# A change to a kernel

A Trainium2 kernel in Tile. Each change is traced through the code before it is run; then its result is given, and at the end why.

## The inputs

From the reference program:

~~~python
D_MODEL = 2048
BATCH = 1
SEQ = 128
DEPTH = 2
DEC_BATCH = 1
DEC_SEQ = 256
PAST_LEN = 128
GRID_W = 64
D_ATT = 1024
D_HY = 1024
D_MIX = D_ATT + D_HY
HEAD_DIM = 128
N_HEADS = D_ATT // HEAD_DIM
N_KV_HEADS = 4
GROUP = N_HEADS // N_KV_HEADS
D_KV = N_KV_HEADS * HEAD_DIM
Q_BLOCK = 128
ROPE_THETA = 10000.0
ROPE_PAIRS_AXIS = HEAD_DIM // 4
SHORT_CONV = 3
POS_BANDS = 16
POS_EMB = 1 + 2 * POS_BANDS
FILT_HID = 64
DECAY_TARGET = 1e-2
FAST_DECAY_PCT = 0.3
SLOW_DECAY_PCT = 1.5
DECAY_SHIFT = 0.05
EPS = 1e-6
SPLIT_Q = D_ATT
SPLIT_K = SPLIT_Q + D_KV
SPLIT_V = SPLIT_K + D_KV
SPLIT_GA = SPLIT_V + D_ATT
SPLIT_HY = SPLIT_GA + 3 * D_HY
D_IN = SPLIT_HY + D_HY
kernel_name = "hymba_attn_hyena_prefix_dit_step"
_drawn_inputs = setup_inputs
def setup_inputs(seed: int = 0) -> dict:
    key = jax.random.key(seed)
    ks = jax.random.split(key, 26)
    def nrm(k, shape, s):
        return jax.random.normal(k, shape, jnp.float32) * s
    return {
        "x_prompt": nrm(ks[0], (BATCH, SEQ, D_MODEL), 1.0),
        "x_sample": nrm(ks[1], (DEC_BATCH, DEC_SEQ, D_MODEL), 1.0),
        "cache_k": nrm(ks[2], (DEC_BATCH, DEPTH, PAST_LEN, N_KV_HEADS, HEAD_DIM), 1.0),
        "cache_v": nrm(ks[3], (DEC_BATCH, DEPTH, PAST_LEN, N_KV_HEADS, HEAD_DIM), 1.0),
        "c": nrm(ks[4], (DEC_BATCH, D_MODEL), 1.0),
        "c_ctx": nrm(ks[5], (D_MODEL,), 1.0),
        "norm_g": 1.0 + nrm(ks[6], (DEPTH, D_MODEL), 0.1),
        "w_ada": nrm(ks[7], (DEPTH, D_MODEL, 3 * D_MODEL), 0.02),
        "b_ada": nrm(ks[8], (DEPTH, 3 * D_MODEL), 0.01),
        "w_in": nrm(ks[9], (DEPTH, D_MODEL, D_IN), D_MODEL ** -0.5),
        "q_norm_g": 1.0 + nrm(ks[10], (DEPTH, HEAD_DIM), 0.1),
        "k_norm_g": 1.0 + nrm(ks[11], (DEPTH, HEAD_DIM), 0.1),
        "conv_w": nrm(ks[12], (DEPTH, SHORT_CONV, 3 * D_HY), 0.5),
        "conv_b": nrm(ks[13], (DEPTH, 3 * D_HY), 0.02),
        "filt_w1": nrm(ks[14], (DEPTH, POS_EMB, FILT_HID), POS_EMB ** -0.5),
        "filt_b1": nrm(ks[15], (DEPTH, FILT_HID), 0.02),
        "filt_w2": nrm(ks[16], (DEPTH, FILT_HID, FILT_HID), FILT_HID ** -0.5),
        "filt_b2": nrm(ks[17], (DEPTH, FILT_HID), 0.02),
        "filt_w3": nrm(ks[18], (DEPTH, FILT_HID, 2 * D_HY), 0.02),
        "filt_freq": 1.0 + nrm(ks[19], (DEPTH, FILT_HID), 0.1),
        "hy_bias": nrm(ks[20], (DEPTH, D_HY), 0.1),
        "w_out": nrm(ks[21], (DEPTH, D_MIX, D_MODEL), D_MIX ** -0.5),
        "final_norm_g": 1.0 + nrm(ks[22], (D_MODEL,), 0.1),
    }
def setup_inputs(seed=0):
    import zlib
    import numpy as np
    out = dict(_drawn_inputs(seed))
    spreads = {}
    factors = {'cache_k': 3.094,
     'b_ada': 4.805,
     'q_norm_g': 8.0,
     'conv_b': 5.052,
     'filt_b1': 4.094,
     'filt_b2': 3.885}
    for name, (base, spread) in spreads.items():
        noise = np.random.default_rng([zlib.crc32(name.encode()), seed]).standard_normal(out[name].shape)
        drawn = base * np.exp(spread * noise) if base else spread * noise
        out[name] = __import__('jax').numpy.asarray(drawn.astype(out[name].dtype))
    for name, factor in factors.items():
        out[name] = (out[name] * factor).astype(out[name].dtype)
    return out
~~~

## The kernel

This version passes the check below.

~~~python
import math
from contextlib import ExitStack
import numpy as np
import concourse.bass as bass
import concourse.tile as tile
from concourse import mybir
from concourse._compat import with_exitstack
F32 = mybir.dt.float32
F32R = mybir.dt.float32r
AF = mybir.ActivationFunctionType
ALU = mybir.AluOpType
AX = mybir.AxisListType
PSUM = bass.MemoryType.PSUM
DRAM = bass.MemoryType.DRAM
D = 2048
KT = 16
LAT = 256
CTX = 128
T = LAT + CTX
HD = 128
EPS = 1e-6
SCALE = 1.0 / math.sqrt(HD)
GRID_W = 64
NL = 2
RAWB = 7
HIB = 4
LOB = 3
PAB = 1
HOW = 'PDPDDDPDDDGGDDDD'
SQ = 3
MAINB = 4
AH = 2
START = 'aaaaaaaaaaaaaaaaakaaaaqaaaakaaqaakaaqakq'
AB = 1
AB0 = 1
FIN = 0
EB = 0.8
W0, W1, W2, W3, W4 = 6, 8, 4, 24, 0
R_Q = [0, 0, 0, 0, 2, 2, 4, 5]
R_X0 = [5, 6] * 4
R_X1 = [5, 6] * 2 + [5] + [4, 4, 4, 3] + [2, 1, 0, 0, 1, 2, 2]
R_G = [2, 1, 1, 0, 0, 1, 3, 4, 4, 6, 6, 6, 6, 6, 5, 0]
R_O = [3] + [5] * 14 + [0]
R_1 = [0] * 12 + [4] * 21 + [1] * 14 + [6] * 5 + [0] * 20
P_0 = [1] * 6 + [0] * 19 + [1] * 6 + [0] * 33
GAP_L, GAP_P = (0, 1, 3, 7, 8, 9, 11, 12), (5, 6)
P_1 = [0] * 72
BUD = 2.0
V_C, V_BADA, V_NG, V_FG, V_CONV, V_QK, V_F = 0, 32, 128, 160, 176, 368, 624
V_W = 627
C_FL, C_IL, C_FC, C_IC, C_RC, C_RS, C_ID, C_TN = 0, 512, 768, 1024, 1280, 1408, 1664, 1792
C_W = 1795
INV2PI = 1.0 / (2.0 * math.pi)
MAGIC = 12582912.0
PI_A = 6.28125
PI_B = float(np.float32(2.0 * math.pi - 6.28125))
PI_B = float(np.frombuffer((np.frombuffer(np.float32(PI_B).tobytes(), np.uint32) & np.uint32(0xFFFFF000)).tobytes(), np.float32)[0])
PI_C = float(np.float32(2.0 * math.pi - 6.28125 - PI_B))
PI_CLAMP = 3.1415925
@with_exitstack
def step_kernel(ctx, tc, xT, vec, cst, delta, zfeat, fw, ada, wb, wc, wo, ck, cv, qk1, yT, nk, nv):
    nc = tc.nc
    pool = lambda name, bufs, **k: ctx.enter_context(tc.tile_pool(name=name, bufs=bufs, **k))
    one = pool("one", 1)
    hip = pool("hip", HIB)
    lop = pool("lop", LOB)
    tp = pool("tp", 3)
    xp = pool("xp", 3)
    sm = pool("sm", 4)
    accs_p = pool("accs_p", PAB)
    accp = pool("accp", 8, space=PSUM)
    adap = accp
    bgp = accp
    dram = pool("dram", 1, space=DRAM)
    XM = one.tile([128, KT, T], F32, name="XM")
    class Quarters:
        def __init__(self, name):
            self.name, self.t = name, [None] * 4
        def buffer(self, j):
            return hpool.tile([128, 1536], F32, name=f"{self.name}{j}b", tag=f"{self.name}{j}")[:, 0:1024]
        def __getitem__(self, key):
            p, kt, c = key
            j = kt // 4
            if self.t[j] is None:
                self.t[j] = hpool.tile([128, 4, T], F32R, name=f"{self.name}{j}", tag=f"{self.name}{j}")
            return self.t[j][p, kt % 4, c]
    pool("gapp", 1).tile([128, 8], F32, name="gap")
    hpool = pool("hpool", 1)
    hh, hl = Quarters("hh"), Quarters("hl")
    C = one.tile([128, C_W], F32, name="C")
    V = one.tile([128, V_W], F32, name="V")
    P1 = one.tile([128, 3072], F32, name="P1")
    P2 = one.tile([128, 4096], F32, name="P2")
    P3 = one.tile([128, 3072], F32, name="P3")
    P4 = one.tile([128, 2560], F32, name="P4")
    acc2 = one.tile([128, T], F32, name="acc2")
    rs = acc2
    scT = one.tile([128, KT, 32], F32, name="scT")
    ones = one.tile([128, 128], F32, name="ones")
    eps = one.tile([128, 1], F32, name="eps")
    mod = [one.tile([128, 48, 2], F32, name=f"mod{l}") for l in range(NL)]
    asc = [one.tile([128, KT, 2], F32, name=f"asc{l}") for l in range(NL)]
    Hd = [[dram.tile([128, 6, 512], F32, name=f"Hd{l}{h}") for h in range(2)] for l in range(NL)]
    x1d = dram.tile([KT, 128, T], F32, name="x1d")
    ident = C[:, C_ID:C_ID + 128]
    FL = C[:, C_FL:C_FL + 512].rearrange("p (s e f) -> p s e f", s=2, e=2)
    ILe = C[:, C_IL:C_IL + 256].rearrange("p (s t) -> p s t", s=2)
    FC = C[:, C_FC:C_FC + 256].rearrange("p (s f) -> p s f", s=2)
    IC = C[:, C_IC:C_IC + 256].rearrange("p (s t) -> p s t", s=2)
    ROPC = C[:, C_RC:C_RC + 128].rearrange("p (m i) -> p m i", m=2)
    ROPS = C[:, C_RS:C_RS + 256].rearrange("p (m d) -> p m d", m=2)
    BADA = V[:, V_BADA:V_BADA + 96].rearrange("p (l f) -> p l f", l=2)
    NG = V[:, V_NG:V_NG + 32].rearrange("p (l f) -> p l f", l=2)
    FG = V[:, V_FG:V_FG + 16]
    CONV = V[:, V_CONV:V_CONV + 192].rearrange("p (l f k) -> p l f k", l=2, k=4)
    QKG = V[:, V_QK:V_QK + 256].rearrange("p (s d) -> p s d", s=2)
    mm = nc.tensor.matmul
    SEG = ((0, LAT, 0), (LAT, T, 1))
    def bg_bank():
        return bgp.tile([128, 512], F32, name="bgb", tag="bk")
    def tt():
        return tp.tile([128, 512], F32, name="tt", tag="tt")
    units = []
    state = {"load": 0, "step": 0, "main": 0, "ada": 0, "owe": 0, "pe": 0}
    held = {"main": 0}
    free = [one.tile([128, 1024], F32, name=f"raw{n}") for n in range(RAWB)]
    hbuf = []
    class Unit:
        def __init__(self, src, kind, **kw):
            self.src, self.kind, self.kw = src, kind, kw
            self.raw, self.nxt, self.dq, self.pe = [None, None], None, 0, 0
            self.mid, self.of, self.inter, self.done = False, None, [], False
            self.lim = [0, 0]
            self.hi, self.lo = [None, None], [None, None]
    def fetch(u, h, of=None):
        u.raw[h] = free.pop(0)
        if of:
            u.of = of
            held[of] += 1
        nc.sync.dma_start(out=u.raw[h], in_=u.src[:, h * 1024:(h + 1) * 1024])
    def release(u, h):
        if u.of == "spare":
            spare.append(u.raw[h])
        elif u.of == "early" and u.lim[h]:
            hbuf.append((u.raw[h], u.lim[h]))
        else:
            free.append(u.raw[h])
        if u.of == "main":
            held["main"] -= 1
    def load_start():
        while state["load"] < 2 * len(units):
            i, h = divmod(state["load"], 2)
            u = units[i]
            ok = [n for n, (_, lim) in enumerate(hbuf) if i <= lim]
            if ok:
                u.of = "early"
                u.raw[h], u.lim[h] = hbuf.pop(ok[0])
                nc.sync.dma_start(out=u.raw[h], in_=u.src[:, h * 1024:(h + 1) * 1024])
            elif free:
                fetch(u, h)
            else:
                break
            if h == 1 and 4 <= i < 8:
                x_load(i - 4)
            state["load"] += 1
    def load_main():
        load_start()
        if state["load"] == 2 * len(units):
            while free and held["main"] < MAINB and state["main"] < 2 * len(mains):
                i, h = divmod(state["main"], 2)
                fetch(mains[i], h, "main")
                state["main"] += 1
    def load_ada(n, p):
        state["pe"] += p
        if state["pe"] and by_pe and len(free) > 1:
            state["pe"] -= 1
            u = by_pe.pop(0)
            for h in range(2):
                fetch(u, h)
            on_pe.append(u)
        while by_dve and len(vq) < n and free:
            i, h = divmod(state["ada"], 2)
            u = by_dve[0]
            fetch(u, h)
            ada_acc(u, h)
            state["ada"] += 1
            if h == 1:
                by_dve.pop(0)
    def split_hi(u, h):
        if u is None or u.kind == "ada" or u.hi[h] is not None:
            return
        if u.raw[h] is None:
            load_main()
        u.hi[h] = hip.tile([128, 1024], F32R, name="hi", tag="hi")
        nc.scalar.copy(u.hi[h], u.raw[h])
    def split_lo(u, h):
        if u is None or u.kind == "ada" or u.lo[h] is not None:
            return
        u.lo[h] = lop.tile([128, 1024], F32R, name="lo", tag="lo")
        nc.vector.tensor_tensor(u.lo[h], u.raw[h], u.hi[h].bitcast(F32), ALU.subtract)
        release(u, h)
    def split(u, h):
        split_hi(u, h)
        split_lo(u, h)
    bg = []
    urgent = []
    fins = []
    def add(fn, cost, after=0):
        bg.append((state["step"] + after, cost, fn))
    def run_urgent():
        now = [x for x in urgent if x[0] <= state["step"]]
        urgent[:] = [x for x in urgent if x[0] > state["step"]]
        for _, fn in now:
            fn()
    def run_fins():
        while fins and fins[0][0] <= state["step"]:
            fins.pop(0)[1]()
    def run_bg(budget):
        run_fins()
        run_urgent()
        run_hq()
        while bg and budget > 0 and bg[0][0] <= state["step"]:
            _, cost, fn = bg.pop(0)
            fn()
            budget -= cost
    def drain_bg():
        while fins:
            fins.pop(0)[1]()
        while urgent:
            urgent.sort(key=lambda x: x[0])
            urgent.pop(0)[1]()
        while bg:
            bg.pop(0)[2]()
    ada_bank = {}
    def ada_mm(u):
        l, ch, kc = u.kw["l"], u.kw["ch"], u.kw["kc"]
        if kc == 0:
            ada_bank[0] = adap.tile([128, 512], F32, name="adab", tag="bk")
        part = ada_bank[0]
        u.done = True
        for t in range(4):
            mm(part[32 * t:32 * t + 32, :], scT[:, kc * 4 + t, :], u.raw[t // 2][:, (t % 2) * 512:(t % 2 + 1) * 512],
               start=(kc == 0), stop=(kc == 3))
        for h in range(2):
            release(u, h)
        if kc == 3:
            v = ((1, 3), (1, 7)).index((l, ch)) if u.of == "spare" else -1
            sb = tt() if v < 0 else accs_p.tile([128, 512], F32, name=f"pa{v}", tag=f"pa{v}")
            nc.scalar.copy(sb, part)
            (fins if FIN else urgent).append((state["step"] + 1, lambda: ada_fin(l, ch, sb)))
    def ada_fin(l, ch, sb):
        if True:
            tb = bg_bank()
            for f in range(4):
                nc.tensor.transpose(tb[:, f * 128:(f + 1) * 128], sb[:, f * 128:(f + 1) * 128], ident)
            red = sm.tile([128, 4, 2], F32, name="red", tag="red")
            nc.vector.tensor_reduce(
                out=red, in_=tb.rearrange("p (f t w) -> p f w t", f=4, t=4)[:, :, 0:2, :], op=ALU.add, axis=AX.X)
            f0 = ch * 4
            nc.vector.tensor_tensor(mod[l][:, f0:f0 + 4, :], red,
                                    BADA[:, l, f0:f0 + 4].unsqueeze(2).to_broadcast([128, 4, 2]), ALU.add)
            if 4 <= ch < 8:
                scale_gain(l, f0)
            if l == 0 and ch < 8:
                ready(ch % 4)
    got, hq = [0] * 4, []
    def ready(j):
        got[j] += 1
        if got[j] == 3:
            for n, ks in enumerate(((0,), (1,), (2,), (3,)) if j < 3 else ((0, 1), (2, 3))):
                hq.append((state["step"] + n * (j < 3), j, [4 * j + k for k in ks]))
    def run_hq(j=-1):
        while hq and (hq[0][0] <= state["step"] or hq[0][1] <= j):
            make_h(0, hq.pop(0)[2])
    def have_rstd():
        rstd2()
        for j in range(4):
            ready(j)
    pacc, sums = {}, []
    def run_sums():
        while sums:
            sums.pop(0)()
    vq, by_pe, by_dve, on_pe = [], [], [], []
    def ada_acc(u, h):
        l, ch, kc = u.kw["l"], u.kw["ch"], u.kw["kc"]
        if kc == 0 and h == 0:
            pacc[0] = {"left": 32}
        st = pacc[0]
        def done():
            st["left"] -= 1
            if st["left"] % 4 == 0:
                release(u, h)
            if st["left"] == 0:
                sums.append(lambda: ada_sum(l, ch, st))
                urgent.append((state["step"] + 1, run_sums))
        def op(t, v):
            if v not in st:
                st[v] = accs_p.tile([128, 512], F32, name=f"pa{v}", tag=f"pa{v}")
            acc = st[v]
            w = u.raw[h][:, t * 512:(t + 1) * 512]
            k = kc * 4 + 2 * h + t
            sc = scT[:, k, v:v + 1]
            if k == 0:
                nc.vector.tensor_scalar(acc, w, sc, None, ALU.mult)
            else:
                nc.vector.scalar_tensor_tensor(out=acc, in0=w, scalar=sc, in1=acc, op0=ALU.mult, op1=ALU.add)
            done()
        for t in range(2):
            for v in range(2):
                vq.append((kc + h + t + v == 0, lambda t=t, v=v: op(t, v)))
    def run_q(n):
        n += state["owe"]
        while n and vq and not (sums and vq[0][0]):
            vq.pop(0)[1]()
            n -= 1
        state["owe"] = min(n, 2)
    def ada_sum(l, ch, acc):
        b = bg_bank()
        for v in range(2):
            for h in range(2):
                o = 64 * v + 32 * h
                mm(b[o:o + 32, 0:256], ones[:, 0:32], acc[v][:, h * 256:(h + 1) * 256], start=True, stop=True)
        sb = tt()
        nc.scalar.copy(sb[:, 0:256], b[:, 0:256])
        urgent.append((state["step"] + 1, lambda: ada_fin2(l, ch, sb)))
    def ada_fin2(l, ch, sb):
        tb = bg_bank()
        for f in range(2):
            nc.tensor.transpose(tb[:, f * 128:(f + 1) * 128], sb[:, f * 128:(f + 1) * 128], ident)
        f0 = ch * 4
        for v in range(2):
            nc.vector.tensor_tensor(
                mod[l][:, f0:f0 + 4, v].rearrange("p (h f) -> p h f", h=2),
                tb[:, 0:256].rearrange("p (f v h w) -> p v h f w", f=2, v=2, h=2)[:, v, :, :, 0],
                BADA[:, l, f0:f0 + 4].rearrange("p (h f) -> p h f", h=2), ALU.add)
        if 4 <= ch < 8:
            scale_gain(l, f0)
    def scale_gain(l, f0):
        k0 = f0 - 16
        nc.vector.scalar_tensor_tensor(
            out=asc[l][:, k0:k0 + 4, :], in0=mod[l][:, f0:f0 + 4, :], scalar=1.0,
            in1=NG[:, l, k0:k0 + 4].unsqueeze(2).to_broadcast([128, 4, 2]), op0=ALU.add, op1=ALU.mult)
    def sumsq(kt):
        sq = tt()
        nc.scalar.activation(sq[:, :T], XM[:, kt, :], AF.Square)
        if kt == 0:
            nc.vector.tensor_copy(acc2, sq[:, :T])
        elif kt < KT - 1:
            nc.vector.tensor_tensor(acc2, acc2, sq[:, :T], ALU.add)
        else:
            rsb[1] = sq
    rsb = {}
    def rstd1():
        sq = rsb[1]
        b = bg_bank()
        for m in range(3):
            for n, a in enumerate((acc2, sq)):
                mm(b[:, m:m + 1], a[:, m * 128:(m + 1) * 128], ones[:, 0:1], start=(n == 0), stop=(n == 1))
        r = sm.tile([128, 3], F32, name="r", tag="r")
        nc.scalar.activation(r, b[:, 0:3], AF.Sqrt, bias=eps, scale=1.0 / D)
        nc.vector.reciprocal(r, r)
        dg = tt()
        for m in range(3):
            nc.vector.tensor_scalar(dg[:, m * 128:(m + 1) * 128], ident, r[:, m:m + 1], None, ALU.mult)
        rsb[1] = dg
    def rstd2():
        dg = rsb[1]
        b2 = bg_bank()
        for m in range(3):
            c = slice(m * 128, (m + 1) * 128)
            mm(b2[:, c], ones, dg[:, c], start=True, stop=True)
        nc.scalar.copy(rs, b2[:, :T])
        rsb[0] = b2
    def make_h(l, kts):
        ts = []
        for kt in kts:
            t = tt()
            ts.append(t)
            r = rsb[0] if kt < 2 else rs
            for a, b, v in SEG:
                nc.vector.scalar_tensor_tensor(out=t[:, a:b], in0=XM[:, kt, a:b], scalar=asc[l][:, kt, v:v + 1],
                                               in1=r[:, a:b], op0=ALU.mult, op1=ALU.mult)
        for kt, t in zip(kts, ts):
            for a, b, v in SEG:
                nc.scalar.activation(hh[:, kt, a:b], t[:, a:b], AF.Identity, bias=mod[l][:, kt, v:v + 1])
        for kt, t in zip(kts, ts):
            for a, b, v in SEG:
                nc.vector.scalar_tensor_tensor(out=hl[:, kt, a:b], in0=t[:, a:b], scalar=mod[l][:, kt, v:v + 1],
                                               in1=hh[:, kt, a:b].bitcast(F32), op0=ALU.add, op1=ALU.subtract)
    def split_mix(kt):
        nc.scalar.copy(hh[:, kt, :], XM[:, kt, :])
        nc.vector.tensor_tensor(hl[:, kt, :], XM[:, kt, :], hh[:, kt, :].bitcast(F32), ALU.subtract)
    def sin_of(out, x):
        k = tt()
        nc.vector.tensor_scalar(k[:, :T], x, INV2PI, MAGIC, ALU.mult, ALU.add)
        nc.vector.tensor_scalar(k[:, :T], k[:, :T], MAGIC, None, ALU.subtract)
        for c in (PI_A, PI_B, PI_C):
            nc.vector.scalar_tensor_tensor(out=x, in0=k[:, :T], scalar=-c, in1=x, op0=ALU.mult, op1=ALU.add)
        nc.vector.tensor_scalar(x, x, PI_CLAMP, -PI_CLAMP, ALU.min, ALU.max)
        nc.scalar.activation(out, x, AF.Sin)
    w3 = [hip.tile([128, 1024], F32, name=f"w3{i}", tag="hi") for i in range(2)]
    fs = lop.tile([128, 640], F32, name="fs", tag="lo")
    fz, fw1, fw2 = fs[:33, 0:T], fs[:33, 384:512], fs[:, 512:640]
    hrow = [P1[0:1, 2048:2560], P1[0:1, 1024:1536]]
    hd1, hd2, fx = P1[:, 1024:1024 + T], P1[:, 1536:1536 + T], P1[:, 2048:2048 + T]
    dl = P1[:, 0:1024]
    win = P2[:, 0:3072].rearrange("p (t c) -> p t c", t=3)
    w3s, w3d = P3[:, 0:1024], P3[:, 1024:2048]
    def ffn(n):
        bias, fr = V[:, V_F + n:V_F + n + 1], V[:, V_F + 2:V_F + 3]
        lhsT, rhs, out = ((fw1, fz, hd1), (fw2, hd1, hd2))[n]
        b = bg_bank()
        mm(b[:, :T], lhsT, rhs, start=True, stop=True)
        nc.vector.tensor_scalar(fx, b[:, :T], bias, fr, ALU.add, ALU.mult)
        sin_of(out, fx)
    def warm(n):
        b = bg_bank()
        for _ in range(n):
            mm(b[:, 0:128], ones, ones, start=True, stop=True)
    def ffn_load():
        nc.vector.memset(fw2, 0.0)
        nc.sync.dma_start(out=fz, in_=zfeat)
        nc.sync.dma_start(out=fw1, in_=fw[0:33, 0:128])
        for l in range(NL):
            nc.sync.dma_start(out=fw2[64 * l:64 * l + 64, 64 * l:64 * l + 64],
                              in_=fw[33 + 64 * l:33 + 64 * l + 64, 0:64])
    def load_hrow(l, hf):
        nc.gpsimd.dma_start(out=hrow[l], in_=fw[289:290, (2 * l + hf) * 512:(2 * l + hf + 1) * 512])
    def filt_prep():
        for l in range(NL):
            load_hrow(l, 0)
        for t in range(3):
            nc.scalar.activation(win[:, t, :], dl, AF.Exp, scale=C[:, C_TN + t:C_TN + t + 1])
        nc.vector.tensor_tensor(w3s, w3[0], w3[1], ALU.add)
        nc.vector.tensor_tensor(w3d, w3[0], w3[1], ALU.subtract)
        for t in range(3):
            nc.vector.tensor_scalar(win[:, t, :], win[:, t, :], 0.05, None, ALU.add)
    pieces = [[P1[:, 0:512], P1[:, 512:1024], P1[:, 2560:3072], P2[:, 3072:3584], P2[:, 3584:4096], P3[:, 2048:2560]],
              [P3[:, 2560:3072]] + [P4[:, 512 * i:512 * (i + 1)] for i in range(5)]]
    def filt_h(hf, t, s):
        bs = [bg_bank() for _ in range(NL)]
        w = w3s if s == 0 else w3d
        c = slice(hf * 512, (hf + 1) * 512)
        for l in range(NL):
            pr = slice(64 * l, 64 * l + 64)
            mm(bs[l], hd2[pr, t * 128:(t + 1) * 128], w[pr, c], start=True, stop=True)
        for l in range(NL):
            dst = pieces[l][t * 2 + s]
            nc.vector.tensor_tensor(dst, bs[l], win[:, t, c], ALU.mult)
            if s == 0 and t != 1:
                nc.vector.tensor_tensor(dst[0:1, :], dst[0:1, :], hrow[l], ALU.add)
                if t == 2 and hf == 0:
                    load_hrow(l, 1)
    def filt_H(l, hf, s):
        bs = [bg_bank() for _ in range(2)]
        o, o2 = pieces[l][s], pieces[l][2 + s]
        for e, x in enumerate((o, o2)):
            mm(bs[e], FL[:, s, e, :], x, start=True, stop=True)
        t = tt()
        nc.scalar.mul(t, bs[0], 1.0 / LAT)
        nc.vector.scalar_tensor_tensor(out=o, in0=bs[1], scalar=1.0 / LAT, in1=t, op0=ALU.mult, op1=ALU.add)
        nc.vector.scalar_tensor_tensor(out=o2, in0=bs[1], scalar=-1.0 / LAT if s == 0 else 1.0 / LAT, in1=t,
                                       op0=ALU.mult, op1=ALU.add if s == 0 else ALU.subtract)
        if hf == 0:
            spill(l, hf, s, (0, 1))
    def filt_Hc(l, hf, s):
        b = bg_bank()
        x = pieces[l][4 + s]
        mm(b, FC[:, s, :], x, start=True, stop=True)
        nc.scalar.mul(x, b, 1.0 / CTX)
        if hf == 0:
            spill(l, hf, s, (2,))
    def spill(l, hf, s, ts):
        for t in ts:
            nc.gpsimd.dma_start(out=Hd[l][hf][:, 2 * t + s, :], in_=pieces[l][t * 2 + s])
    qT = P1.rearrange("p (h t) -> p h t", h=8)
    kT = P2[:, 0:2048].rearrange("p (h t) -> p h t", h=4)
    VV = P2[:, 2048:4096].rearrange("p (t c) -> p t c", t=4)
    def tr4(src, dst):
        b = bg_bank()
        for h in range(4):
            nc.tensor.transpose(b[:, h * 128:(h + 1) * 128], src[:, h * 128:(h + 1) * 128], ident)
        nc.scalar.copy(dst, b.rearrange("p (h t) -> p h t", h=4))
    def qk_norm(l, g, m):
        isk = g == 2
        R = P4 if isk else P3
        r = R[:, m * 512:(m + 1) * 512]
        sq = tt()
        nc.scalar.activation(sq, r, AF.Square)
        ss = sm.tile([128, 4], F32, name="ss", tag="ss")
        nc.vector.tensor_reduce(out=ss, in_=sq.rearrange("p (h d) -> p h d", h=4), op=ALU.add, axis=AX.X)
        c = 1.0 if isk else 1.0 / (SCALE * SCALE)
        nc.vector.tensor_scalar(ss, ss, c / HD, c * EPS, ALU.mult, ALU.add)
        nc.scalar.activation(ss, ss, AF.Sqrt)
        nc.vector.reciprocal(ss, ss)
        r3 = r.rearrange("p (h d) -> p h d", h=4)
        for h in range(4):
            nc.scalar.mul(r3[:, h, :], r3[:, h, :], ss[:, h:h + 1])
        nc.vector.tensor_tensor(r3, r3, QKG[:, 1 if isk else 0, :].unsqueeze(1).to_broadcast([128, 4, 128]), ALU.mult)
        src = r
        if m < 2:
            o = R[:, 1536 + m * 512:1536 + (m + 1) * 512]
            sw = tt()
            o4 = o.rearrange("p (h i two) -> p h i two", h=4, two=2)
            c2 = ROPC[:, m, :].unsqueeze(1).unsqueeze(3).to_broadcast([128, 4, 64, 2])
            s2 = ROPS[:, m, :].rearrange("p (i two) -> p i two", two=2)
            r4 = r.rearrange("p (h i two) -> p h i two", h=4, two=2)
            nc.vector.tensor_tensor(o4, r4, c2, ALU.mult)
            w4 = sw.rearrange("p (h i two) -> p h i two", h=4, two=2)
            for e in range(2):
                nc.vector.tensor_tensor(w4[:, :, :, e], r4[:, :, :, 1 - e],
                                        s2[:, :, e].unsqueeze(1).to_broadcast([128, 4, 64]), ALU.mult)
            nc.vector.tensor_tensor(o, o, sw, ALU.add)
            src = o
        elif isk:
            nc.gpsimd.dma_start(out=nk[l], in_=r)
        if isk:
            c0 = m * 128 if m < 2 else 384
            dst = kT[:, :, c0:c0 + 128]
        else:
            dst = qT[:, 4 * g:4 * g + 4, m * 128:(m + 1) * 128]
        urgent.append((state["step"] + 1, lambda: tr4(src, dst)))
    def v_evac(l, m, bank):
        t = m if m < 2 else 3
        nc.scalar.copy(VV[:, t, :], bank)
        if m == 2:
            nc.gpsimd.dma_start(out=nv[l], in_=VV[:, 3, :])
    def load_cache(l):
        t = tt()
        nc.gpsimd.dma_start(out=t, in_=ck[l])
        nc.gpsimd.dma_start(out=VV[:, 2, :], in_=cv[l])
        return t
    turn = {"p": 0, "pt": 0}
    def prob():
        turn["p"] = (turn["p"] + 1) % 2
        return P4[:, turn["p"] * 384:(turn["p"] + 1) * 384]
    def probT():
        turn["pt"] = (turn["pt"] + 1) % 2
        return P4[:, 768 + turn["pt"] * 768:768 + (turn["pt"] + 1) * 768].rearrange("p (k t) -> p k t", k=3)
    def softmax(b, n, p):
        mx = sm.tile([128, 1], F32, name="mx", tag="mx")
        nc.vector.tensor_reduce(out=mx, in_=b[:, :n], op=ALU.max, axis=AX.X, negate=True)
        z = sm.tile([128, 1], F32, name="z", tag="z")
        nc.scalar.activation(p, b[:, :n], AF.Exp, bias=mx, accum_out=z)
        nc.vector.reciprocal(z, z)
        nc.scalar.mul(p, p, z)
    def att_lat(h):
        kv = h // 2
        st = {}
        def s1():
            st["p"] = []
            for qb in range(2):
                b = bg_bank()
                mm(b[:, :384], qT[:, h, qb * 128:(qb + 1) * 128], kT[:, kv, 0:384], start=True, stop=True)
                p = prob()
                softmax(b, 384, p)
                st["p"].append(p)
        def s2():
            pt = probT()
            for qb in range(2):
                b = bg_bank()
                for k in range(3):
                    nc.tensor.transpose(b[:, k * 128:(k + 1) * 128], st["p"][qb][:, k * 128:(k + 1) * 128], ident)
                nc.scalar.copy(pt[:, :, qb * 128:(qb + 1) * 128], b[:, :384].rearrange("p (k t) -> p k t", k=3))
            st["pt"] = pt
        def s3():
            b = bg_bank()
            for k in range(3):
                mm(b[:, :256], VV[:, k, kv * 128:(kv + 1) * 128], st["pt"][:, k, :], start=(k == 0), stop=(k == 2))
            nc.scalar.copy(XM[:, h, :LAT], b[:, :256])
        return s1, s2, s3
    def att_ctx(kv):
        st = {}
        def s1():
            st["p"] = []
            for i in range(2):
                b = bg_bank()
                mm(b[:, :128], qT[:, 2 * kv + i, 256:384], kT[:, kv, 384:512], start=True, stop=True)
                p = prob()
                softmax(b, 128, p[:, :128])
                st["p"].append(p)
        def s2():
            pt = probT()
            b = bg_bank()
            for i in range(2):
                nc.tensor.transpose(b[:, i * 128:(i + 1) * 128], st["p"][i][:, :128], ident)
            nc.scalar.copy(pt[:, 0, :], b[:, :256])
            st["pt"] = pt
        def s3():
            b = bg_bank()
            mm(b[:, :256], VV[:, 3, kv * 128:(kv + 1) * 128], st["pt"][:, 0, :], start=True, stop=True)
            nc.scalar.copy(XM[:, 2 * kv:2 * kv + 2, LAT:T], b[:, :256].rearrange("p (h t) -> p h t", h=2))
        return s1, s2, s3
    def queue_attention():
        items = [att_lat(h) for h in range(8)] + [att_ctx(k) for k in range(4)]
        n = len(items)
        for j in range(n + 2):
            def go(j=j):
                if j >= 2:
                    items[j - 2][2]()
                if 1 <= j <= n:
                    items[j - 1][1]()
                if j < n:
                    items[j][0]()
            add(go, 3.2, j)
    zT = P3.rearrange("p (t c) -> p t c", t=3)
    Hh = P2[:, 0:3072].rearrange("p (j c) -> p j c", j=6)
    Y = P1.rearrange("p (j c) -> p j c", j=6)
    CS = [P4[:, 512 * i:512 * (i + 1)] for i in range(4)]
    def conv(l, f, bank, out):
        w = lambda k: CONV[:, l, f, k:k + 1]
        nc.scalar.activation(out, bank[:, :T], AF.Identity, bias=w(3), scale=w(1))
        for a, b, _ in SEG:
            for k, o, i in ((0, a + 1, a), (2, a, a + 1)):
                n = b - a - 1
                nc.vector.scalar_tensor_tensor(out=out[:, o:o + n], in0=bank[:, i:i + n], scalar=w(k),
                                               in1=out[:, o:o + n], op0=ALU.mult, op1=ALU.add)
    def z_transpose(i, z):
        b = bg_bank()
        for t in range(3):
            nc.tensor.transpose(b[:, t * 128:(t + 1) * 128], z[:, t:LAT:2] if t < 2 else z[:, LAT:T], ident)
        nc.scalar.copy(zT[:, :, i * 128:(i + 1) * 128], b[:, :384].rearrange("p (t c) -> p t c", t=3))
    def load_H(l, hf):
        nc.sync.dma_start(out=Hh, in_=Hd[l][hf])
    sx = P2[:, 3072:4096].rearrange("p (j c) -> p j c", j=2)
    def cmul(k, c, s):
        y, h = Y[:, 2 * k:2 * k + 2, :], Hh[:, 2 * k:2 * k + 2, :]
        nc.vector.tensor_tensor(y, c.unsqueeze(1).to_broadcast([128, 2, 512]), h, ALU.mult)
        nc.vector.tensor_tensor(sx, s.unsqueeze(1).to_broadcast([128, 2, 512]), h, ALU.mult)
        nc.vector.tensor_tensor(y[:, 0, :], y[:, 0, :], sx[:, 1, :], ALU.subtract)
        nc.vector.tensor_tensor(y[:, 1, :], y[:, 1, :], sx[:, 0, :], ALU.add)
    def hy_fwd_ctx(hf):
        c = slice(hf * 512, (hf + 1) * 512)
        bs = [bg_bank() for _ in range(2)]
        for s in range(2):
            mm(bs[s], FC[:, s, :], zT[:, 2, c], start=True, stop=True)
        cmul(2, bs[0], bs[1])
    def hy_fwd_lat(hf):
        c = slice(hf * 512, (hf + 1) * 512)
        for s in range(2):
            bs = [bg_bank() for _ in range(2)]
            for e in range(2):
                mm(bs[e], FL[:, s, e, :], zT[:, e, c], start=True, stop=True)
            t = tt()
            nc.scalar.copy(t, bs[0])
            nc.vector.tensor_tensor(CS[2 * s], t, bs[1], ALU.add)
            if s == 0:
                nc.vector.tensor_tensor(CS[1], t, bs[1], ALU.subtract)
            else:
                nc.vector.scalar_tensor_tensor(out=CS[3], in0=t, scalar=-1.0, in1=bs[1], op0=ALU.mult, op1=ALU.add)
    def hy_mul(k):
        cmul(k, CS[k], CS[2 + k])
    def hy_fold():
        for r, op in enumerate((ALU.add, ALU.subtract)):
            nc.vector.tensor_tensor(P4[:, 1024 * r:1024 * (r + 1)], P1[:, 0:1024], P1[:, 1024:2048], op)
    def hy_inv(hf, i):
        b = bg_bank()
        c = slice(i * 128, (i + 1) * 128)
        for e in range(2):
            o = b[:, e * 128:(e + 1) * 128]
            mm(o, CS[2 * e][:, c], FL[:, 0, 1, :] if e else ILe[:, 0, :], start=True, stop=False)
            mm(o, CS[3 - 2 * e][:, c], FL[:, 1, 1, :] if e else ILe[:, 1, :], start=False, stop=True)
        for s in range(2):
            mm(b[:, LAT:T], Y[:, 4 + s, c], IC[:, s, :], start=(s == 0), stop=(s == 1))
        f = 8 + hf * 4 + i
        xl = XM[:, f, :LAT].rearrange("p (i e) -> p i e", e=2)
        nc.vector.tensor_tensor(xl, xl, b[:, :LAT].rearrange("p (e i) -> p i e", e=2), ALU.mult)
        nc.vector.tensor_tensor(XM[:, f, LAT:], XM[:, f, LAT:], b[:, LAT:T], ALU.mult)
    accs = {}
    def b_mm(u):
        l, g, kc = u.kw["l"], u.kw["g"], u.kw["kc"]
        if kc == 0:
            accs[g] = [accp.tile([128, 512], F32, name="acc", tag="bk") for _ in range(3)]
        for h in range(2):
            wh = u.hi[h].rearrange("p (k n) -> p k n", k=2)
            wl = u.lo[h].rearrange("p (k n) -> p k n", k=2)
            for m in range(3):
                for k in range(2):
                    kt = kc * 4 + h * 2 + k
                    ms = slice(m * 128, (m + 1) * 128)
                    first = kt == 0
                    last = kt == 15
                    mm(accs[g][m], hh[:, kt, ms], wh[:, k, :], start=first, stop=False)
                    mm(accs[g][m], hh[:, kt, ms], wl[:, k, :], start=False, stop=False)
                    mm(accs[g][m], hl[:, kt, ms], wh[:, k, :], start=False, stop=last)
                if u.mid and (h, m) != (1, 2):
                    run_bg(0)
                if u.inter and (h, m) in ((0, 0), (0, 2), (1, 1)):
                    ada_mm(u.inter.pop(0))
    def b_evac(u):
        l, g, kc = u.kw["l"], u.kw["g"], u.kw["kc"]
        if kc != 3:
            return
        for m in range(3):
            if g == 3:
                v_evac(l, m, accs[g][m])
            else:
                nc.scalar.copy((P4 if g == 2 else P3)[:, m * 512:(m + 1) * 512], accs[g][m])
                wait = (0, 3, 4)[m] if l == 0 and g == 2 else m
                urgent.append((state["step"] + wait, lambda m=m: qk_norm(l, g, m)))
    def a_mm(u):
        b = accp.tile([128, 512], F32, name="acc", tag="bk")
        u.bank = b
        for h in range(2):
            for k in range(8):
                kt = h * 8 + k
                wh = u.hi[h][:, k * 128:(k + 1) * 128]
                wl = u.lo[h][:, k * 128:(k + 1) * 128]
                mm(b[:, :T], wh, hh[:, kt, :], start=(kt == 0), stop=False)
                mm(b[:, :T], wh, hl[:, kt, :], start=False, stop=False)
                mm(b[:, :T], wl, hh[:, kt, :], start=False, stop=(kt == 15))
    x1c = {}
    def a_evac(u):
        l, f, b = u.kw["l"], u.kw["f"], u.bank
        if f < 8:
            s = tt()
            nc.scalar.activation(s[:, :T], b[:, :T], AF.Silu)
            nc.vector.tensor_tensor(XM[:, f, :], XM[:, f, :], s[:, :T], ALU.mult)
        elif f >= 32:
            s = tt()
            nc.scalar.activation(s[:, :T], b[:, :T], AF.Silu)
            nc.vector.tensor_tensor(XM[:, f - 24, :], XM[:, f - 24, :], s[:, :T], ALU.mult)
        else:
            i, part = (f - 8) % 8, (f - 8) // 8
            if part == 0:
                conv(l, f - 8, b, XM[:, 8 + i, :])
            elif part == 1:
                x1c[i] = xp.tile([128, T], F32, name="x1c", tag="xz")
                conv(l, f - 8, b, x1c[i])
            else:
                z = xp.tile([128, T], F32, name="z", tag="xz")
                conv(l, f - 8, b, z)
                zz = xp.tile([128, T], F32, name="zz", tag="xz")
                nc.vector.tensor_tensor(zz, z, x1c[i], ALU.mult)
                urgent.append((state["step"] + 1, lambda: z_transpose(i, zz)))
                if i % 4 == 3:
                    hf = i // 4
                    add(lambda: load_H(l, hf), 0.0, 1)
                    add(lambda: hy_fwd_lat(hf), 3.4, 2)
                    add(lambda: hy_mul(0), 2.5, 3)
                    add(lambda: hy_mul(1), 2.5, 4)
                    add(lambda: hy_fwd_ctx(hf), 2.5, 5)
                    add(lambda: hy_fold(), 2.5, 6)
                    for c in range(4):
                        add(lambda c=c: hy_inv(hf, c), 1.3, 7)
    def load_xo(u):
        l, f = u.kw["l"], u.kw["f"]
        u.xo = xp.tile([128, T], F32, name="xo", tag="xz")
        nc.gpsimd.dma_start(out=u.xo[:, :T], in_=xT[:, f, :] if l == 0 else x1d[f])
    def o_evac(u):
        l, f, b = u.kw["l"], u.kw["f"], u.bank
        for a, e, v in SEG:
            nc.vector.scalar_tensor_tensor(out=XM[:, f, a:e], in0=b[:, a:e], scalar=mod[l][:, 32 + f, v:v + 1],
                                           in1=u.xo[:, a:e], op0=ALU.mult, op1=ALU.add)
        def fill(n):
            if l == 0:
                for _ in range(n):
                    ada_mm(gap.pop(0))
        if f == 15:
            while on_pe:
                ada_mm(on_pe.pop(0))
            fill(1)
        sumsq(f)
        if f == 15:
            rstd1()
            fill(1)
        if l == 1:
            nc.scalar.mul(XM[:, f, :], XM[:, f, :], FG[:, f:f + 1])
        if f == 15:
            rstd2()
            fill(3)
        if l == 0:
            nc.gpsimd.dma_start(out=x1d[f], in_=XM[:, f, :])
    def final():
        for v, fs in ((1, (0, 1)), (1, (2, 3)), (0, (11,)), (1, (4, 5)), (0, (12,)), (1, (6, 7)), (0, (13,)),
                      (1, (8, 9)), (0, (14,)), (0, (15,)), (1, (10,))):
            for f in fs:
                (nc.vector if v else nc.gpsimd).tensor_tensor(
                    XM[:, f, :], XM[:, f, :], rsb[0][:, :T] if v else rs, ALU.mult)
            nc.sync.dma_start(out=yT[:, fs[0]:fs[-1] + 1, :], in_=XM[:, fs[0]:fs[-1] + 1, :])
    def ada_units(l, ch, how="P"):
        return [Unit(ada[l, ch, kc], "ada", l=l, ch=ch, kc=kc, how=how) for kc in range(4)]
    def k_unit(l, j):
        return Unit(wb[l, 2, j], "b", l=l, g=2, kc=j)
    def layer_units(l):
        us = []
        for g in (0, 1, 3)[1 - l:]:
            us += [Unit(wb[l, g, kc], "b", l=l, g=g, kc=kc) for kc in range(4)]
        fs = list(range(8, 16))
        for i in range(8):
            fs += [16 + i, 24 + i]
        fs += list(range(8)) + list(range(32, 40))
        us += [Unit(wc[l, f], "a", l=l, f=f) for f in fs]
        us += [Unit(wo[l, f], "o", l=l, f=f) for f in range(16)]
        return us
    def q_unit(l, j):
        return Unit(wb[l, 0, j], "b", l=l, g=0, kc=j)
    sc = [ada_units(0, 4 + j) for j in range(4)]
    sh = [ada_units(0, j) for j in range(4)]
    lists = {"a": [u for j in range(4) for u in sc[j] + sh[j]], "k": [k_unit(0, j) for j in range(4)],
             "q": [q_unit(0, j) for j in range(4)]}
    units += [lists[x].pop(0) for x in START]
    n_start = len(units) - 2
    chunks = [(0, ch) for ch in range(8, 12)] + [(1, ch) for ch in (4, 0, 5, 1, 6, 2, 7, 3)]
    chunks += [(1, ch) for ch in range(8, 12)]
    for (l, ch), how in zip(chunks, HOW):
        if how != "G":
            (by_pe if how == "P" else by_dve).extend(ada_units(l, ch, how))
    nth = [i for i, u in enumerate(units) if u.kind == "ada"]
    for j in range(4):
        for x in (hh, hl):
            hbuf.append((x.buffer(j), nth[8 * j + 7]))
    gap = ada_units(1, 3) + ada_units(1, 7)
    spare = [p[:, 1024 * i:1024 * (i + 1)] for p, n in ((P1, 3), (P2, 4), (P3, 3), (P4, 2)) for i in range(n)]
    mains = []
    for l in range(NL):
        us = ([k_unit(1, j) for j in range(4)] if l else []) + layer_units(l)
        for u, n, p in zip(us, R_1 if l else R_Q + R_X0 + R_X1 + R_G + R_O, P_1 if l else P_0):
            u.dq, u.pe = n, p
        mains += us
    stream = [u for u in units if u.kind != "ada"] + mains
    for a, b in zip(stream, stream[1:]):
        a.nxt = b
    def start():
        nc.vector.memset(scT, 0.0)
        nc.vector.memset(ones, 1.0)
        nc.vector.memset(eps, EPS)
        ffn_load()
        nc.sync.dma_start(out=V, in_=vec)
        for h in range(2):
            fetch(units[0], h)
        state["load"] = 2
        nc.scalar.activation(scT[:, :, 0:2], V[:, V_C:V_C + 32].rearrange("p (k v) -> p k v", v=2), AF.Silu)
        warm(W0)
        ffn(0)
        warm(W1)
        nc.sync.dma_start(out=C, in_=cst)
        for i in range(2):
            nc.sync.dma_start(out=w3[i], in_=fw[161:161 + 128, i * 1024:(i + 1) * 1024])
        nc.sync.dma_start(out=dl, in_=delta)
    def x_load(q):
        nc.sync.dma_start(out=XM[:, 4 * q:4 * q + 4, :], in_=xT[:, 4 * q:4 * q + 4, :])
    with tc.manual_schedule():
        start()
        at = lambda n, fn: urgent.append((n, fn))
        at(1, lambda: warm(W2))
        at(1, lambda: ffn(1))
        at(1, lambda: warm(W3))
        at(1, filt_prep)
        for i in range(4):
            at(7 + i, lambda i=i: [sumsq(k) for k in range(4 * i, 4 * i + 4)])
        at(11, rstd1)
        at(12, have_rstd)
        hs_t, H_t = [], []
        for hf in range(2):
            hs_t.append([(1.02, lambda hf=hf, t=t, s=s: filt_h(hf, t, s)) for s in (1, 0) for t in range(3)])
            H_t.append([x for s in (1, 0) for l in range(NL) for x in (
                (1.7, lambda l=l, hf=hf, s=s: filt_H(l, hf, s)), (0.86, lambda l=l, hf=hf, s=s: filt_Hc(l, hf, s)))])
        order = hs_t[0] + H_t[0][:5] + hs_t[1][:1] + H_t[0][5:7] + hs_t[1][1:2] + H_t[0][7:] + hs_t[1][2:] + H_t[1]
        for cost, fn in order:
            add(fn, cost, 2)
        for i, u in enumerate(units + mains):
            if u.done:
                continue
            load_main()
            startup = i < n_start
            u.mid = startup
            if startup and u.kind != "ada":
                for v in units[i + 1:]:
                    if v.kind != "ada":
                        break
                    u.inter.append(v)
            if startup or u.kind != "ada":
                state["step"] += 1
            if u.kind == "ada":
                def ahead(h0, h1, n):
                    for nu in units[i + 1:i + n]:
                        if nu.kind != "ada":
                            for h in range(h0, h1):
                                split(nu, h)
                            break
                if startup:
                    ahead(0, 2, AB)
                    ahead(0, 1, AB0)
                ada_mm(u)
                ahead(0, 2, AH)
                if startup:
                    run_bg(BUD)
                continue
            l = u.kw["l"]
            if u.kind == "b" and u.kw["g"] == 2:
                kc = u.kw["kc"]
                if l == 1 and kc == 0:
                    nc.gpsimd.dma_start(out=V[:, V_QK:V_QK + 256], in_=qk1)
                    make_h(l, [0])
                    make_h(l, [1])
                    make_h(l, [2, 3])
                    ada_mm(gap.pop(0))
                if kc in (1, 3) and l == 0:
                    drain_bg()
                if kc == 1 and l == 0:
                    for j in range(NL):
                        for s in range(2):
                            spill(j, 1, s, (0, 1, 2))
            if u.kind == "o" and u.kw["f"] == 0:
                split_mix(15)
            if u.kind == "o" and u.kw["f"] == SQ:
                w = sm.tile([128, 3], F32, name="r", tag="r")
                nc.scalar.activation(w[:, 0:1], eps, AF.Sqrt)
            if u.nxt is not None and u.nxt.kind == "o":
                load_xo(u.nxt)
            if u.kind == "o" and l == 0 and u.kw["f"] in GAP_L:
                v = gap[GAP_L.index(u.kw["f"]) - (2 if u.kw["f"] > GAP_P[1] else 0)]
                v.of = "spare"
                for h in range(2):
                    v.raw[h] = spare.pop(0)
                    nc.sync.dma_start(out=v.raw[h], in_=v.src[:, h * 1024:(h + 1) * 1024])
            if u.kind == "b" and u.kw["g"] == 3 and u.kw["kc"] == 0:
                cache = load_cache(l)
                add(lambda t=cache: tr4(t, kT[:, :, 256:384]), 0.5, 1)
            if startup:
                run_urgent()
            if u.kind == "b" and l == 0 and u.kw["g"] in (0, 2):
                run_hq(u.kw["kc"])
            split(u, 0)
            split(u, 1)
            near = u.nxt is not None and (not startup or u.nxt.raw[1] is not None)
            if near:
                split(u.nxt, 0)
            {"b": b_mm, "a": a_mm, "o": a_mm}[u.kind](u)
            early = u.kind == "b" and u.kw["g"] == 2 and l == 1 and u.kw["kc"] < 3
            if early:
                k0 = 4 * u.kw["kc"] + 4
                make_h(l, [k0, k0 + 1])
            if near:
                split(u.nxt, 1)
                if not startup:
                    split_hi(u.nxt.nxt, 0)
            load_main()
            if early:
                make_h(l, [k0 + 2, k0 + 3])
            if u.kind == "a" and u.kw["f"] == 39:
                drain_bg()
                for kt in range(15):
                    split_mix(kt)
            {"b": b_evac, "a": a_evac, "o": o_evac}[u.kind](u)
            if u.kind == "a" and u.kw["f"] == 8:
                queue_attention()
            if startup:
                run_bg(EB)
                continue
            if near:
                split(u.nxt.nxt, 0)
                split_hi(u.nxt.nxt, 1)
            load_main()
            run_bg(2.5)
            while on_pe:
                ada_mm(on_pe.pop(0))
            if u.kind == "o" and l == 0 and u.kw["f"] in GAP_P:
                ada_mm(gap.pop(0))
            run_q(u.dq)
            v = u.nxt
            if v is not None:
                load_ada(v.dq + (v.nxt.dq if v.nxt is not None else 0), v.pe)
        assert not (vq or by_pe or by_dve or on_pe or gap)
        drain_bg()
        final()
PERM = np.concatenate([np.arange(0, LAT, 2), np.arange(1, LAT, 2)])
def shape_constants():
    c = np.zeros((128, C_W), np.float32)
    def dft(L):
        th = math.pi * (2 * np.arange(L) + 1) / (2 * L)
        a = np.arange(L)[:, None] * th[None, :]
        return np.cos(a), np.sin(a)
    fl = np.stack(dft(LAT))[:, :, :128].reshape(2, 128, 2, 128)
    c[:, C_FL:C_FL + 512] = fl.transpose(1, 0, 2, 3).reshape(128, 512)
    c[:, C_IL:C_IL + 256] = fl[:, :, 0, :].transpose(2, 0, 1).reshape(128, 256)
    fc = np.stack(dft(CTX))
    c[:, C_FC:C_FC + 256] = fc.transpose(1, 0, 2).reshape(128, 256)
    c[:, C_IC:C_IC + 256] = fc.transpose(2, 0, 1).reshape(128, 256)
    t = np.arange(LAT)
    pairs = HD // 4
    inv = (np.float32(10000.0) ** (-np.arange(pairs, dtype=np.float32) / np.float32(pairs))).astype(np.float32)
    ang = np.concatenate([(t // GRID_W).astype(np.float32)[:, None] * inv,
                          (t % GRID_W).astype(np.float32)[:, None] * inv], axis=-1).astype(np.float64)
    s2 = np.repeat(np.sin(ang), 2, axis=1)
    s2[:, 0::2] *= -1
    c[:, C_RC:C_RC + 128] = np.cos(ang).reshape(2, 128, 64).transpose(1, 0, 2).reshape(128, 128)
    c[:, C_RS:C_RS + 256] = s2.reshape(2, 128, 128).transpose(1, 0, 2).reshape(128, 256)
    c[:, C_ID:C_ID + 128] = np.eye(128)
    tl = np.arange(LAT, dtype=np.float32) / np.float32(LAT - 1)
    tx = np.arange(CTX, dtype=np.float32) / np.float32(CTX - 1)
    c[:, C_TN:C_TN + 3] = -np.concatenate([tl[PERM], tx]).reshape(3, 128).T
    z = []
    for L, tn in ((LAT, tl), (CTX, tx)):
        w = (np.float32(2.0 * math.pi) * np.arange(L, dtype=np.float32) / np.float32(L)).astype(np.float32)
        bands = np.linspace(1e-4, 15, 16, dtype=np.float32)
        a = (w[:, None] * bands).astype(np.float32).astype(np.float64)
        z.append(np.concatenate([tn[:, None], np.cos(a), -np.sin(a)], axis=1).astype(np.float32))
    z[0] = z[0][PERM]
    zfeat = np.ascontiguousarray(np.concatenate(z).T)
    lo, hi = math.log(1e-2) / 1.5, math.log(1e-2) / 0.3
    delta = np.abs(np.linspace(lo, hi, 1024, dtype=np.float32))
    delta = np.ascontiguousarray(np.broadcast_to(delta, (128, 1024)))
    return c, zfeat, delta
def kernel(**inputs):
    import concourse.bacc as _bacc
    from concourse.bass_utils import run_bass_kernel_spmd as _run
    i = {k: np.asarray(v) for k, v in inputs.items()}
    dt = i["x_sample"].dtype
    cont = np.ascontiguousarray
    xT = cont(np.concatenate([i["x_sample"][0].T, i["x_prompt"][0].T], axis=1).reshape(KT, 128, T).transpose(1, 0, 2))
    feat = lambda a, n: a.reshape(a.shape[:-1] + (n, 128))
    vec = np.zeros((128, V_W), dt)
    vec[:, V_C:V_C + 32] = feat(np.stack([i["c"][0], i["c_ctx"]]), KT).transpose(2, 1, 0).reshape(128, 32)
    vec[:, V_BADA:V_BADA + 96] = feat(i["b_ada"], 48).transpose(2, 0, 1).reshape(128, 96)
    vec[:, V_NG:V_NG + 32] = feat(i["norm_g"], KT).transpose(2, 0, 1).reshape(128, 32)
    vec[:, V_FG:V_FG + 16] = feat(i["final_norm_g"], KT).T
    cw = np.concatenate([i["conv_w"], i["conv_b"][:, None]], axis=1)
    vec[:, V_CONV:V_CONV + 192] = feat(cw, 24).transpose(3, 0, 2, 1).reshape(128, 192)
    vec[:, V_QK:V_QK + 256] = np.stack([i["q_norm_g"][0], i["k_norm_g"][0]]).reshape(1, 256)
    for n, k in enumerate(("filt_b1", "filt_b2", "filt_freq")):
        vec[:, V_F + n] = i[k].reshape(128)
    qk1 = cont(np.broadcast_to(np.stack([i["q_norm_g"][1], i["k_norm_g"][1]]).reshape(1, 256), (128, 256)))
    fw = np.zeros((290, 2048), dt)
    fw[0:33, 0:128] = i["filt_w1"].transpose(1, 0, 2).reshape(33, 128)
    fw[33:161, 0:64] = i["filt_w2"].reshape(128, 64)
    fw[161:289] = i["filt_w3"].reshape(128, 2048)
    fw[289] = i["hy_bias"].reshape(2048)
    ada = cont(i["w_ada"].reshape(2, 4, 4, 128, 12, 512).transpose(0, 4, 1, 3, 2, 5).reshape(2, 12, 4, 128, 2048))
    wi = i["w_in"]
    wb = cont(wi[:, :, :2048].reshape(2, 4, 4, 128, 4, 512).transpose(0, 4, 1, 3, 2, 5).reshape(2, 4, 4, 128, 2048))
    wc = cont(wi[:, :, 2048:].reshape(2, KT, 128, 40, 128).transpose(0, 3, 2, 1, 4).reshape(2, 40, 128, 2048))
    wo = cont(i["w_out"].reshape(2, KT, 128, 16, 128).transpose(0, 3, 2, 1, 4).reshape(2, 16, 128, 2048))
    ck = cont(i["cache_k"][0].reshape(2, 128, 512))
    cv = cont(i["cache_v"][0].reshape(2, 128, 512))
    cst, zfeat, delta = shape_constants()
    arrs = dict(xT=xT, vec=vec, cst=cst, delta=delta, zfeat=zfeat, fw=fw, ada=ada, wb=wb, wc=wc, wo=wo, ck=ck, cv=cv, qk1=qk1)
    outs = dict(yT=(128, KT, T), nk=(2, 128, 512), nv=(2, 128, 512))
    nc = _bacc.Bacc("TRN2", target_bir_lowering=False, num_devices=1)
    args = {k: nc.dram_tensor(f"in_{k}", a.shape, mybir.dt.from_np(a.dtype), kind="ExternalInput").ap()
            for k, a in arrs.items()}
    args.update({k: nc.dram_tensor(f"out_{k}", s, F32, kind="ExternalOutput").ap() for k, s in outs.items()})
    with tile.TileContext(nc) as tc:
        step_kernel(tc, **args)
    r = _run(nc, [{f"in_{k}": a for k, a in arrs.items()}], core_ids=[0]).results[0]
    y = r["out_yT"].transpose(2, 1, 0).reshape(T, D)
    return (cont(y[LAT:]).reshape(1, 128, D), cont(y[:LAT]).reshape(1, 256, D),
            r["out_nk"].reshape(1, 2, 128, 4, 128), r["out_nv"].reshape(1, 2, 128, 4, 128))
~~~

## The check

Each version is built for the chip and then run in the instruction-level simulator with its race detector on. The run must end, and the outputs must be finite and agree with the reference within bounds. A version can fail by a data race, a semaphore race, a deadlock, NaN or inf, wrong values, a read of memory that it has not written, or a refusal by the build. The simulator fills memory that was never written with NaN and refuses most reads of bytes that still belong to an earlier tile. Tile gives a tile its slot at its first write; tiles of one tag take their slots in the order in which the code first writes them, while other ready work may be reordered; a deadlock over slots is found when the kernel is built. The race detector takes semaphore waits and drains, with what follows from them, as order. Queue order serves between TensorE's matmuls and transposes, except in the row-tile case below; on another engine it does not order a compute instruction's write after an earlier compute instruction's read, whatever the distance. It also counts as data races, when nothing orders them, two engines on one PSUM bank and 32-partition quadrant, reads included; two matmuls from different row tiles of one tiling mode into one bank and quadrant; and two Pool instructions in which different Q7 cores both read or both write the same 16 partitions, the cores being counted from each operand's start partition. A wait on an engine's compute instruction covers its earlier compute instructions. Most reads of SBUF or PSUM bytes last written under another tensor's name are refused, padding included.

## Change 1, to the kernel above

~~~diff
--- before.py
+++ after.py
@@ -26,7 +26,7 @@
 HIB = 4
 LOB = 3
 PAB = 1
-HOW = 'PDPDDDPDDDGGDDDD'
+HOW = 'PDPDDDDDDDGGDDDD'
 SQ = 3
 MAINB = 4
 AH = 2
@@ -37,12 +37,12 @@
 EB = 0.8
 W0, W1, W2, W3, W4 = 6, 8, 4, 24, 0
 R_Q = [0, 0, 0, 0, 2, 2, 4, 5]
-R_X0 = [5, 6] * 4
-R_X1 = [5, 6] * 2 + [5] + [4, 4, 4, 3] + [2, 1, 0, 0, 1, 2, 2]
-R_G = [2, 1, 1, 0, 0, 1, 3, 4, 4, 6, 6, 6, 6, 6, 5, 0]
-R_O = [3] + [5] * 14 + [0]
+R_X0 = [6] * 8
+R_X1 = [6] * 4 + [6] + [5, 5, 5, 5] + [4, 3, 2, 1, 1, 2, 2]
+R_G = [2, 2, 2, 1, 1, 2, 4, 5, 6, 6, 6, 6, 6, 6, 5, 0]
+R_O = [4] + [6] * 14 + [0]
 R_1 = [0] * 12 + [4] * 21 + [1] * 14 + [6] * 5 + [0] * 20
-P_0 = [1] * 6 + [0] * 19 + [1] * 6 + [0] * 33
+P_0 = [1] * 8 + [0] * 56
 GAP_L, GAP_P = (0, 1, 3, 7, 8, 9, 11, 12), (5, 6)
 P_1 = [0] * 72
 BUD = 2.0
@@ -178,7 +178,7 @@
             for h in range(2):
                 fetch(u, h)
             on_pe.append(u)
-        while by_dve and len(vq) < n and free:
+        while by_dve and len(vq) < n and free and (gap == [] or by_dve[0].kw["ch"] < 8 or by_dve[0].kw["l"] == 0):
             i, h = divmod(state["ada"], 2)
             u = by_dve[0]
             fetch(u, h)
~~~

### Trace

1. The hunks, in order.
- `HOW`: position 6 goes from P to D. `chunks` is (0,8),(0,9),(0,10),(0,11),(1,4),(1,0),(1,5),(1,1),(1,6),(1,2),(1,7),(1,3),(1,8)..(1,11), so chunk (1,5) moves from `by_pe` to `by_dve`. This touches tags `pa0`/`pa1`, the raw buffers, `mod[1][:, 20:24]` and `asc[1][:, 4:8]`.
- `R_X0`, `R_X1`, `R_G`, `R_O`: the `dq` budgets of layer-0 main units, which pace `run_q` and `load_ada`.
- `P_0`: eight ones at indices 0..7; the length is still 64.
- `load_ada`: a new guard holds back layer-1 chunks with ch >= 8 until `gap` is empty.

2. List lengths. `R_X1` has 4+1+4+7 = 16 entries, so the total is 8+8+16+16+16 = 64. Layer 0 has `(0, 1, 3)[1:]`, giving 8 b units, 40 a units and 16 o units, also 64. The zip covers all of them.

3. `by_pe`. It now holds (0,8) and (0,10), 8 units. `load_ada` receives `v.pe` of `u.nxt`, and only from non-startup units. `n_start = 40 - 2 = 38`. START ends in "akq", so k3 (index 38) and q3 (index 39) are non-startup. q3 passes `mains[0].pe`, and mains[0..6] pass the `pe` of mains[1..7]. All eight ones arrive. The old string delivered 6+6 = 12 for three P chunks, which agrees with this count. `state["pe"]` keeps any credit not used while `len(free) <= 1`, so `by_pe` can still drain later. `ada_bank[0]` is used by (0,8) and then by (0,10), kc 0..3 in order, long before the gap units.

4. `by_dve` order with the new string: (0,9),(0,11),(1,4),(1,0),(1,5),(1,1),(1,6),(1,2), then G for (1,7),(1,3), then (1,8)..(1,11). Each chunk has 4 units × 2 halves × 4 ops = 32 ops. The eight unguarded chunks need 256 ops.

5. The new layer-0 budget.
- `R_Q` sums to 13.
- `R_X0` sums to 48, cumulative 61.
- `R_X1` sums to 24+6+20+15 = 65, cumulative 126.
- `R_G` sums to 2+2+2+1+1+2+4+5 = 19, plus 36, plus 5, which is 60, cumulative 186.
- `R_O` sums to 4+84 = 88, cumulative 274.

The old budget was 13+44+50+51+73 = 231, for seven chunks or 224 ops. The slack was 7 and is now 18, before stalls.

6. Which line needs (1,2), and why timing matters. `ada_mm` handles the gap chunks with `v = ((1, 3), (1, 7)).index((l, ch))` and `accs_p.tile(... tag=f"pa{v}")`. The pool has `PAB = 1`, one slot per tag. `gap` is (1,3) kc0..3 followed by (1,7) kc0..3. The pops are:
- o f=5 takes (1,3)k0 and f=6 takes k1.
- In `o_evac` f=15, `fill(1)` takes k2, `fill(1)` takes k3, which writes a new `pa0` tile, and `fill(3)` takes (1,7) k0..2.
- Layer-1 k unit kc=0 takes (1,7)k3, which writes `pa1`.

Question: is a DVE chunk's accumulator still open at f=15? If so, its later ops and its `ada_sum` come after the new `pa0` write, and with a single slot they give a cycle where they stand behind work that needs that write. So (1,2) must be summed by f=15, and (1,8) must not have started.

7. (1,8) starting early. The guard reads `gap == [] or ch < 8 or l == 0`. For (1,8) the last two terms are false, and `gap` empties only at layer-1 k0. No op of (1,8) is queued before then, so the surplus budget of 18 cannot open an accumulator. At layer-1 k0, (1,7)k3 writes `pa1`, and `ada_fin` is queued for step+1. `R_1` starts with twelve zeros. `load_ada(v.dq + v.nxt.dq)` first has n > 0 at unit index 10, and `run_q` gets a nonzero `dq` at index 12.

8. The carried `owe`. With `vq` empty, `state["owe"] = min(n, 2)` stays at 2. At the end of index 10, `load_ada(4)` queues 4 ops. At index 11, `run_q(0)` has n = 2 and runs two ops of (1,8). That is eleven steps after both `ada_fin` calls have been traced, so the `pa` slots have been released by then. The early start is harmless.

9. Does (1,2) finish in time? Losses come from two places.
- `run_q` stops at `sums and vq[0][0]`, the first op of a chunk while the previous sum is pending. `run_sums` fires at step+1, inside `run_bg(2.5)`, before the next `run_q`. The remainder of that step is lost except for `owe` <= 2. With `dq` <= 6 and at least one op executed, the remainder is at most 5, so at most 3 are lost per boundary.
- A short `vq` when `free` is empty also loses budget.

Tracing with no starvation:
- Cumulative 13, then 19, 25, 31. The next step runs 1 op to reach 32, with remainder 5 and owe 2, losing 3.
- Next come 40, 46, 52, 58 at the end of X0.
- X1: 64 exactly, then 70, 76, 82, 88, 93. The next step runs 3 ops to 96 with owe 2. Then 103, 108, 112, 115, 117, 118, 119, 121, 123.
- G: 125, 127, then 128 with owe 1. Then 130, 131, 133, 137, 142, 148, 154, 160 exactly, 166, 172, 178, 183, 183.
- O: f0 gives 187. f1 runs 5 ops to 192 with owe 1. Then 199, 205, 211, 217, 223 at f6. f7 runs 1 op to 224 with owe 2, losing 3. Then f8 gives 232, followed by 238, 244, 250, and 256 at f12.

The sum runs at f13 and `ada_fin2` at f14, both before f15. The margin is two steps of 6 ops.

10. Starvation. Six ops per step consume 1.5 raw halves per step. `RAWB = 7` and `MAINB = 4` leave 3 buffers beside the main ones. During the first eight steps, PE units also take 2 buffers each step, released by `ada_mm(on_pe.pop(0))` within the next step. Budgets there are small, 13 in all. Later steps have 3 buffers, 12 ops' worth, against a need of 6. A half-consumed buffer plus two fresh ones supplies at least 9 ops. The X0 steps are therefore covered, unless delayed PE units spill into them and cost a few ops out of the 12 spare.

11. Readers of the moved chunk. (1,5) completes at op 160 during G. `ada_fin2` writes `mod[1][:, 20:24, v]` for both v and calls `scale_gain` because `4 <= ch < 8`. `make_h(1, [4, 5])` runs at layer-1 k0, far later. (0,9) and (0,11) are done by op 64, ahead of the `o_evac` reads of `mod[0][:, 32 + f]`. `ada_fin` calls `ready` only for `l == 0 and ch < 8`, so nothing is dropped.

12. Layer-1 budget. It is 84+14+30 = 128, exactly four chunks, and unchanged.
- With owe 2 from step 8: 2, then +4 per step reaches 30 after seven steps. The eighth step runs 2 ops to 32 and carries 2.
- Then 38 up to 62, then 64 with owe 2, at the sixteenth step of 4. Five steps remain: 70, 74, 78, 82, 86.
- Fourteen ones: 96 after ten, then 100.
- The sixes: 106, 112, 118, 124, 128.

All 128 ops finish by index 51. The o units of layer 1 start at index 52, and f=12 reads chunk (1,11) at index 64. The closing `assert` holds.

13. Banks and tags. The extra `ada_sum` uses the existing `bg_bank`, `tt` and `pa` tags and removes one long-lived `adab` bank. No space grows, and Tile tracks every access for its semaphores.

14. Weighing. No certain fault is found. The riskiest point is the single-slot `pa0` write at o f=15. The guard in `load_ada` closes it from the (1,8) side, and the count of 256 ops by f12 closes it from the (1,2) side. Buffer starvation could erode that margin and give a slot deadlock. The forecast is a pass.

Verdict before the run: it passes the check (chance of passing: 80 in 100).

### Result

The version passed the check. It also gave the right result on a Trainium2 chip.

## Why change 1 passed

A near version deadlocked:

~~~text
DeadlockException: Deadlock detected!
Tile pa0_6622 (needed by I-6623, InstTensorCopy from kernel.py::249) is waiting for a slot of tag 'pa0' (without tag= or offset=, a tile's tag is its name) of pool 'accs_p' (bufs=1); all of that tag's slots are held by pa0_6456.
If the tiles on a line above must be live at the same time, raise bufs= for their tag or give some of them another tag.
  line 1044, in kernel: with tile.TileContext(nc) as tc:
~~~

From that version to this one:

~~~diff
--- before.py
+++ after.py
@@ -179,5 +179,5 @@
                 fetch(u, h)
             on_pe.append(u)
-        while by_dve and len(vq) < n and free:
+        while by_dve and len(vq) < n and free and (gap == [] or by_dve[0].kw["ch"] < 8 or by_dve[0].kw["l"] == 0):
             i, h = divmod(state["ada"], 2)
             u = by_dve[0]
~~~

The risk is the single slot of tag `pa0` (`PAB = 1`). It serves both the accumulators of `ada_acc` and the copy `nc.scalar.copy(sb, part)` for gap chunk (1,3), traced in `o_evac` at f=15. The rule comes from the message: a new `pa0` tile waits until the holder of the slot is released.

Counted from the code with no buffer shortage (not run), the eight unguarded chunks, 256 ops, end at o f=12, and f=13 and f=14 still offer 6 ops each. Without the guard, chunk (1,8) is fetched, opens `pa0` and stops at 12 of 32 ops. Its other ops wait behind the twelve zeros of `R_1`, after `ada_fin(1, 3)` and the `make_h` that reads its result, and these need the blocked copy. The message names neither chunk. Its line 249 is `nc.scalar.copy(sb, part)`, and tag `pa0` there means chunk (1,3), so pa0_6622 is the copy's tile. The holder pa0_6456 is the accumulator of (1,8), the only `pa0` tile that the missing guard lets in ahead of that copy. That deadlock was found at build, so no program existed.

The added condition `gap == [] or ... ["ch"] < 8 or ... ["l"] == 0` holds (1,8) back until layer-1 k0 pops the last gap unit. The original kernel has the same copy without a guard. There the budget of 231, less 7 lost at chunk boundaries, equals its 224 ops, which leaves nothing for (1,8).

The trace in hindsight. Step 7 decided it, with the hazard set out in step 6 and the count of step 9 (256 ops at f=12, recounted and correct).

Step 12 is false in "start at index 52" and "at index 64". Layer 1 has 4 k, 12 b and 40 a units, so o starts at 56 and f=12 is index 68. Step 8 is false in "eleven steps after both": `ada_fin(1, 3)` is traced at index 0 and `ada_fin(1, 7)` at index 1, so index 11 is ten steps after the later one. Neither error changes the outcome.

Step 10 rested on an estimate of free buffers. The successful build settles that doubt and the closing `assert`.

To carry over. When a change raises the pacing budgets of queued work that shares a one-slot tag with another writer, count where the surplus budget goes. Check that it cannot open the next accumulator before that writer's tile has been written and read.
